# A change to a kernel

A Trainium2 kernel in raw Bass. Each change is traced through the code before it is run; then its result is given, and at the end why.

## The inputs

From the reference program:

~~~python
D_MODEL = 1024
BATCH = 1
SEQ = 512
DEPTH = 1
DEC_BATCH = 8
DEC_SEQ = 1
PAST_LEN = 4096
PAGE_SIZE = 128
W_SCONV = D_MODEL
K_SCONV = 3
W_CCONV = D_MODEL
K_CCONV = 31
D_IN_ALL = 3 * W_SCONV + 2 * W_CCONV + 2 * D_MODEL
N_EXPERTS = 64
TOP_K = 8
N_GROUPS = 8
TOPK_GROUPS = 4
D_EXPERT = D_MODEL // 4
D_SHARED = D_EXPERT
ROUTED_SCALE = 2.5
RMS_EPS = 1e-6
LN_EPS = 1e-5
kernel_name = "hybrid_gconv_conformer_moe_step"
_drawn_inputs = setup_inputs
def setup_inputs(seed: int = 0) -> dict:
    key = jax.random.key(seed)
    ks = list(jax.random.split(key, 40))
    nrm = lambda k, shape, s: jax.random.normal(k, shape, jnp.float32) * s
    L, D, E, F = DEPTH, D_MODEL, N_EXPERTS, D_EXPERT
    return {
        'x_prompt': nrm(ks[0], (BATCH, SEQ, D), 1.0),
        'x_sample': nrm(ks[1], (DEC_BATCH, DEC_SEQ, D), 1.0),
        'state_sconv': nrm(ks[2], (L, DEC_BATCH, K_SCONV - 1, W_SCONV), 1.0),
        'state_cconv': nrm(ks[3], (L, DEC_BATCH, K_CCONV - 1, W_CCONV), 0.5),
        'c_prompt': nrm(ks[4], (BATCH, D), 1.0),
        'c_sample': nrm(ks[5], (DEC_BATCH, D), 1.0),
        'w_ada': nrm(ks[6], (L, D, 6 * D), 0.5 * D ** -0.5),
        'b_ada': nrm(ks[7], (L, 6 * D), 0.02),
        'g_pre1': 1.0 + nrm(ks[8], (L, D), 0.02),
        'g_post1': 1.0 + nrm(ks[9], (L, D), 0.02),
        'g_pre2': 1.0 + nrm(ks[10], (L, D), 0.02),
        'g_post2': 1.0 + nrm(ks[11], (L, D), 0.02),
        'w_in': nrm(ks[12], (L, D, D_IN_ALL), D ** -0.5),
        'w_sconv': nrm(ks[13], (L, K_SCONV, W_SCONV), K_SCONV ** -0.5),
        'w_out_a': nrm(ks[14], (L, W_SCONV, D), W_SCONV ** -0.5),
        'w_cconv': nrm(ks[15], (L, K_CCONV, W_CCONV), K_CCONV ** -0.5),
        'b_cconv': nrm(ks[16], (L, W_CCONV), 0.02),
        'ln_g': 1.0 + nrm(ks[17], (L, W_CCONV), 0.02),
        'ln_b': nrm(ks[18], (L, W_CCONV), 0.02),
        'w_out_b': nrm(ks[19], (L, W_CCONV, D), W_CCONV ** -0.5),
        'b_out_b': nrm(ks[20], (L, D), 0.02),
        'w_o': nrm(ks[21], (L, D, D), D ** -0.5),
        'w_router': nrm(ks[22], (L, D, E), D ** -0.5),
        'e_bias': nrm(ks[23], (L, E), 0.01),
        'w1': nrm(ks[24], (L, E, D, F), D ** -0.5),
        'w3': nrm(ks[25], (L, E, D, F), D ** -0.5),
        'w2': nrm(ks[26], (L, E, F, D), F ** -0.5),
        'ws1': nrm(ks[27], (L, D, D_SHARED), D ** -0.5),
        'ws3': nrm(ks[28], (L, D, D_SHARED), D ** -0.5),
        'ws2': nrm(ks[29], (L, D_SHARED, D), D_SHARED ** -0.5),
    }
def setup_inputs(seed=0):
    import zlib
    import numpy as np
    out = dict(_drawn_inputs(seed))
    spreads = {}
    factors = {'g_post1': 3.122, 'g_post2': 8.0, 'ln_g': 5.758}
    for name, (base, spread) in spreads.items():
        noise = np.random.default_rng([zlib.crc32(name.encode()), seed]).standard_normal(out[name].shape)
        drawn = base * np.exp(spread * noise) if base else spread * noise
        out[name] = __import__('jax').numpy.asarray(drawn.astype(out[name].dtype))
    for name, factor in factors.items():
        out[name] = (out[name] * factor).astype(out[name].dtype)
    return out
~~~

## The kernel

This version passes the check below. Parts that the changes do not touch are left out, as marked.

~~~python
from contextlib import ExitStack
import concourse.bass as bass
from concourse import mybir
F32 = mybir.dt.float32
F32R = mybir.dt.float32r
F16 = mybir.dt.float16
I32 = mybir.dt.int32
U32 = mybir.dt.uint32
ALU = mybir.AluOpType
ACT = mybir.ActivationFunctionType
AX = mybir.AxisListType
ds = bass.ds
P = 128
RMS_EPS = 1e-6
LN_EPS = 1e-5
ROUTED_SCALE = 2.5
# ... lines 17 to 23 left out
):
    D = x_prompt.shape[2]
    NP = x_prompt.shape[1]
    NS = x_sample.shape[0]
    T = NP + NS
    HT = T // 2
    C = D // P
    KS, KC = w_sconv.shape[1], w_cconv.shape[1]
    E, FE = w1.shape[1], w1.shape[3]
    TT = (T + P - 1) // P
    LAST = T - (TT - 1) * P
    TOPK, NG, TOPG = 8, 8, 4
    EG = E // NG
    NSEQ = NS + 1
    STRIP = P // 2
    STRIPS = (T * TOPK + E * (STRIP - 1)) // STRIP
    STEPS = (STRIPS + 3) // 4 * 2
    JOBS = STEPS + 2
# ... lines 42 to 48 stand in the diff
        def sb(name, shape, dt=F32):
            return ctx.enter_context(nc.sbuf_tensor(name, shape, dt))
        def sem(name):
            return ctx.enter_context(nc.semaphore(name))
        SLOT = 6144
        RING = 4
        R = C * T
# ... lines 56 to 65 left out
        ring = sb("ring", [P, RING, SLOT])
        x_areas = parts(("xpad", 2 * R, F32), ("cv_lo", R, F32R), ("va_lo", R, F32R), ("m_lo", R, F32R))
        xe = parts(("before_xe", R + D, F32), ("xe", D, F32))[1][:, :].rearrange("p (c s) -> p c s", c=C)
        act5 = sb("act5", [P, 5 * R])
# ... lines 70 to 97 left out
        sbrow = act5[0:120, 4 * R:4 * R + 2 * D].rearrange("p (a d) -> p a d", a=2)
        o = 2 * R
        x1tok = act5[:, o:o + TT * D].rearrange("p (i d) -> p i d", i=TT)
        o += 2 * TT * D + 160
        hx = act5[:, o:o + 2 * D].rearrange("p (b d) -> p b d", b=2)
# ... lines 103 to 109 stand in the diff
            return xflat[:, n * RE:(n + 1) * RE].rearrange("p (i e) -> p i e", i=TT)
        score, tmpr = rt(0), rt(1)
        o = 2 * RE
        eq, eqm = (xflat[:, o + n * TOPK * E:o + (n + 1) * TOPK * E].rearrange("p (k e) -> p k e", k=TOPK) for n in range(2))
        o += 2 * TOPK * E
        sm = xflat[:, o:o + 13 * TT * 8].rearrange("p (n k) -> p n k", n=13)
        o += 9 * TT * 8
        assert o <= 2 * D
        o += 4 * TT * 8
        sel, selm, repl = (xflat[:, o + n * RE:o + (n + 1) * RE].rearrange("p (i e) -> p i e", i=TT) for n in range(3))
        rank1, place_of = sel, repl
# ... lines 121 to 131 stand in the diff
        ident = sb("ident", [P, P])
        avg = sb("avg", [P, P])
        upper = sb("upper", [P, P], F16)
        ones16 = sb("ones16", [P, P], F16)
        firstrow = sb("firstrow", [NSEQ, P])
        CG = 4
        fold = sb("fold", [P, NSEQ])
        eps = sb("eps", [P, 2])
# ... lines 140 to 153 left out
        grow = conv[0:NSEQ, 0:D]
        wr = conv[:, D:D + C * E].rearrange("p (k e) -> p k e", k=C)
        sg = sb("sg", [P, T])
        scr = sb("scr", [P, 4, T])
        ain, acs, abs_, vv = (scr[:, n, :] for n in range(4))
        rs = sb("rs", [P, T])
# ... lines 160 to 169 stand in the diff
        fold2 = tail[:, :, :].rearrange("p c n -> p (c n)")[:, 256:256 + E]
        w13 = [w6[:, a:a + 4096].rearrange("p (m n) -> p m n", m=2) for a in slot_at]
        w2raw = [w6[:, a + 4096:a + 6144].rearrange("p (k n) -> p k n", k=FT) for a in slot_at]
        ws13 = ring[:, 0, 0:4096].rearrange("p (m n) -> p m n", m=2)
# ... lines 174 to 177 left out
        iot = sb("iot", [P, P])
        tokp1 = sb("tokp1", [P, TT])
        valid = sb("valid", [P, TT])
        slotid = sb("slotid", [P, 1])
        ioti = cbuf(4).bitcast(I32)
        scT = parts(("scT", C * P // CG, F32))[0][:, :].rearrange("p (c s) -> p c s", c=C)
# ... lines 184 to 190 stand in the diff
        first_at, steps_of, used_by, half_of, few = (table[:, n, :] for n in range(5))
        gidx = sb("gidx", [P, 6], I32)
        sidx = sb("sidx", [P, 6], I32)
        red = sb("red", [P, 4])
        ps = ctx.enter_context(nc.psum_tensor("ps", [P, 8, 512], F32))
        V_ADA, V_PRE1, V_POST1, V_PRE2, V_SC, V_BC, V_LG, V_LB, V_OB = 0, 48, 56, 64, 72, 96, 104, 112, 120
        V_WC, V_SA, V_POST2 = 128, 376, 504
        consts = sem("consts")
        crow_in, vrow_in, x_in, st_in, late_in = (sem(n) for n in ("crow_in", "vrow_in", "x_in", "st_in", "late_in"))
        out_done = sem("out_done")
        w_big = [sem(f"w_big_{s}") for s in range(DEEP)]
        w2_in = [sem(f"w2_in_{s}") for s in range(DEEP)]
        spill = sem("spill")
        w_late = sem("w_late")
        w_raw = [sem(f"w_raw_{s}") for s in range(NU)]
        items_used = sem("items_used")
        dve_step = sem("dve_step")
        pool_step = sem("pool_step")
        names = ("w_hi w_lo ada_row arow_done ada_T h_dve va_hi_act va_lo_pool h_lo_dve cv_lo_dve m_lo_dve sg_done ain_done acs_done abs_done glu_done ada2_done u_done v_done va_done "
                 "pa_chain pool_chain "
# ... lines 211 to 229 stand in the diff
        block = ctx.enter_context(nc.Block())
        @block.sync
        def _(sp):
# ... lines 233 to 260 left out
            for k in range(3 * C):
                w = (w_out_a, w_out_b, w_o)[k // C]
# ... lines 263 to 268 stand in the diff
            sp.wait_ge(out_done, 16 * 6)
            sp.wait_ge(S["x1_dve"], C)
            def up_weights(e, slot):
                for w_, m in ((w1, 0), (w3, 1)):
                    sp.dma_start(w13[slot][:, m],
                                 w_[0, ds(e, 1), :, :].rearrange("a (p k) n -> p (a k n)", p=P)).then_inc(w_big[slot], 16)
            def down_weights(e, slot):
                sp.dma_start(w2raw[slot],
                             w2[0, ds(e, 1), :, :].rearrange("a (k p) n -> p (a k) n", p=P)).then_inc(w2_in[slot], 16)
# ... lines 278 to 284 left out
            sp.wait_ge(rows_out[0], 16 * 3)
            sp.wait_ge(rows_out[1], 16 * 2)
            up_weights(4, 5)
            down_weights(4, 5)
# ... lines 289 to 294 stand in the diff
                steps = sp.value_load(used_by[0:1, ds(before, 1)], min_val=1, max_val=STEPS)
                sp.wait_ge(S["ex3"], steps)
                passed()
                up_weights(e, slot)
                sp.wait_ge(S["ex_y"], steps + 1)
# ... lines 300 to 308 left out
            sp.wait_ge(S["ex_y"], steps + 1)
            passed()
            sp.dma_start(x1back[:, 0:TT - 1, :], x1_dram[0:NP, :].rearrange("(i p) d -> p i d", p=P)).then_inc(spill, 16)
            sp.dma_start(x1back[0:LAST, TT - 1, :], x1_dram[NP:T, :]).then_inc(spill, 16)
            steps = sp.value_load(used_by[0:1, E - 3:E - 2], min_val=1, max_val=STEPS)
# ... lines 314 to 339 stand in the diff
        @block.gpsimd
        def _(pool):
            n_step = [0]
            def link(ins):
                n_step[0] += 1
                ins.then_inc(pool_step, 1)
                pool.wait_ge(pool_step, n_step[0])
            for n in ("glu_done", "u_done", "va_done", "acs_done", "abs_done", "ain_done", "ada2_done", "v_done",
                      "m_done", "t_cp", "ex_yd", "ex_y"):
                pool.sem_inc(S[n], 1)
            pool.sem_inc(S["w_lo"], NU)
            pool.sem_inc(S["g_done"], 2)
            pool.sem_inc(S["m_chain"], 4)
            pool.sem_inc(S["yb_free"], 3)
            link(pool.memset(ident[:, :], 0.0))
            pool.affine_select(out=ident[:, :], in_=ident[:, :], compare_op=ALU.not_equal, fill=1.0, base=0,
                               pattern=[[-1, P]], channel_multiplier=1).then_inc(consts, 1)
            pool.memset(avg[:, :], 1.0 / D).then_inc(consts, 1)
            pool.memset(eps[:, 0:1], RMS_EPS).then_inc(consts, 1)
            pool.memset(eps[:, 1:2], LN_EPS).then_inc(consts, 1)
# ... lines 360 to 395 left out
            with pool.Fori(0, C // 2) as it:
                for jj in range(2):
                    j = it * 2 + jj
                    for i in range(NU):
                        f = NU * jj + i
                        split_lo(it * 14 + (f + 2), (i + 2) % NU, f % 2)
                        if i == 3:
# ... lines 403 to 405 left out
                            pool.tensor_tensor(up[:, KS - 1:], acs[:, 0:NP], ain[:, 0:NP], ALU.mult).then_inc(S["pool_chain"], 1)
                            pool.tensor_tensor(us[:, :, KS - 1], acs[:, NP:T], ain[:, NP:T], ALU.mult).then_inc(S["pool_chain"], 1)
# ... lines 408 to 411 left out
                            pool.tensor_copy(tail[:, ds(j, 1), 38:40].rearrange("p a n -> p (a n)"), up[:, NP:NP + 2]).then_inc(S["pool_chain"], 1)
                            pool.wait_ge(S["pool_chain"], j * 4 + 4)
                            pool.tensor_copy(tail[:, ds(j, 1), 40:48].rearrange("p a n -> p (a n)"), us[:, :, KS - 1]).then_inc(S["u_done"], 1)
                        if i == 5:
                            gated(j)
                        if jj == 1 and i in (2, 3, 4, 6):
                            with pool.If(it > C // 2 - 2):
                                for c in {2: (0, 1), 3: (2, 3), 4: (4, 5), 6: (6, 7)}[i]:
# ... lines 420 to 434 stand in the diff
                pool.tensor_copy(gidx[:, u:u + 1], idxT[:, ds(p, 1)]).then_inc(S["gcopy"], 1)
                pool.wait_ge(S["gcopy"], p + 1)
                wait_here()
# ... lines 438 to 443 stand in the diff
                pool.wait_ge(S["scopy"], p + 1)
# ... lines 445 to 451 stand in the diff
            def step(it, u, gone, first=False):
# ... lines 453 to 463 stand in the diff
                for u in range(2):
                    step(it, u, 0, True)
# ... lines 466 to 478 stand in the diff
                ins.then_inc(S[name], 1)
            act.dma_start(c_tok[0:1, :], c_prompt).then_inc(crow_in, 16)
            act.dma_start(c_tok[1:NSEQ, :], c_sample).then_inc(crow_in, 16)
# ... lines 482 to 498 left out
            act.dma_start(ebias[:, :], e_bias.to_broadcast([P, E])).then_inc(late_in, 16)
# ... lines 500 to 591 left out
            def silu(j):
                act.wait_ge(S["ln_dve"], j + 1)
                for dst in (s_hi, cv):
                    ins = act.activation(dst[:, j, :], cv[:, j, :], ACT.Silu, bias=vecs[:, V_LB + j:V_LB + j + 1],
                                         scale=vecs[:, V_LG + j:V_LG + j + 1])
# ... lines 597 to 662 left out
            for c in range(C):
                act.wait_ge(S["x1n_dve"], c + 1)
                mark(act.activation(hT[:, c, 0:NP], hT[:, c, 0:NP], ACT.Identity, bias=ada[:, 3, c, 0:1],
                                    scale=s1[:, c, 0:1]), "h2_act")
# ... lines 667 to 707 left out
            def first_rows(done):
                act.wait_ge(S["exT"], done)
                act.activation(flat(xe[:, 0:4, :]), ps[:, 0, :], ACT.Copy).then_inc(S["xe_act"], 1)
# ... lines 711 to 717 stand in the diff
            pairs = act.value_load(few[0:1, 0:1], min_val=E // 4, max_val=STEPS // 2)
            with act.Fori(0, pairs) as it:
                for u in range(2):
                    p = it * 2 + u
# ... lines 722 to 753 stand in the diff
            def link(ins, name=None, wait=True):
                key = name or "dve_step"
                counts[key] = counts.get(key, 0) + 1
                ins.then_inc(S[name] if name else dve_step, 1)
                if wait:
                    dve.wait_ge(S[name] if name else dve_step, counts[key])
            tt, ts, stt = dve.tensor_tensor, dve.tensor_scalar, dve.scalar_tensor_tensor
            def bc(ap, n):
                return ap.unsqueeze(len(ap.shape)).to_broadcast(list(ap.shape) + [n])
            dve.wait_ge(S["xrt_act"], 2)
            link(dve.reciprocal(rs[:, :], rs[:, :]))
            for c in range(C):
                link(tt(hT[:, c, :], xT[:, c, :], rs[:, :], ALU.mult), "xn_dve", wait=False)
# ... lines 767 to 787 left out
            with dve.Fori(0, C // 2) as it:
                for jj in range(2):
                    j = it * 2 + jj
                    n = [0]
                    def chain(ins):
                        n[0] += 1
                        ins.then_inc(S["pa_chain"], 1)
                        if n[0] > 1:
                            dve.wait_ge(S["pa_chain"], j * KA + (n[0] - 1))
                    def at(ap3):
                        return ap3.rearrange("p a n -> p (a n)")
# ... lines 799 to 806 left out
                    acc = [ps[:, 6, :], ps[:, 7, :]]
# ... lines 808 to 873 left out
            with dve.Fori(0, 2) as it:
                for jj in range(4):
# ... lines 876 to 884 left out
                    tt(mj, mj, gj, ALU.add).then_inc(S["m_done"], 1)
                    dve.wait_ge(S["m_done"], j + 10)
                    tt(m_lo[:, ds(j, 1), :].rearrange("p a t -> p (a t)"), mj, hj, ALU.subtract).then_inc(S["m_lo_dve"], 1)
            dve.wait_ge(S["tailrows_act"], 1)
            tt(fold2, ident[:, 0:E], ident[:, E:2 * E], ALU.add).then_inc(S["p2_dve"], 1)
# ... lines 890 to 896 left out
            for c in range(C + 1):
                if c < C:
                    stt(out=tT[:, c, 0:NP], in0=tT[:, c, 0:NP], scalar=ada[:, 2, c, 0:1], in1=rs[:, 0:NP],
                        op0=ALU.mult, op1=ALU.mult).then_inc(S["t_dve"], 1)
                if c > 0:
                    dve.wait_ge(S["t_dve"], c)
# ... lines 903 to 908 stand in the diff
            for c in range(C):
                link(tt(hT[:, c, 0:NP], xT[:, c, 0:NP], rs[:, 0:NP], ALU.mult), "x1n_dve", wait=False)
            for i in range(3, TT):
                n, b = (P if i < TT - 1 else LAST), (0, 2, 6, 0, 2)[i]
# ... lines 913 to 916 left out
            link(dve.memset(score[:, TT - 1, :], 0.5), "score0_dve")
            strips, incl, base1, one64, below = (e64[:, n, :] for n in range(5))
# ... lines 919 to 924 stand in the diff
            gs, g8, gi, gm, gneg, t8, wk8, wsum, wk9, val8 = (s8(n) for n in range(10))
            gi_u = s8(10).bitcast(U32)
            row_i = s8(11).bitcast(I32)
            place = s8(12).bitcast(I32)
            top = eq
            for i in range(TT):
                for q in range(NG):
                    link(dve.max(out=top[:, q, 8 * i:8 * i + 8], in_=sel[:, i, q * EG:(q + 1) * EG]),
                         wait=(i == TT - 1 and q == NG - 1))
            tops = top[:, :, 0:8 * TT].rearrange("p q (i r) -> p i q r", r=8)
            link(tt(gs, tops[:, :, :, 0], tops[:, :, :, 1], ALU.add))
            for i in range(TT):
                link(dve.max(out=g8[:, i, :], in_=gs[:, i, :]), wait=(i == TT - 1))
            link(dve.memset(g8[:, :, TOPG:8], -2 * NEG))
            for i in range(TT):
                link(dve.match_replace(out=gm[:, i, :], in_to_replace=g8[:, i, :], in_values=gs[:, i, :], imm_value=2 * NEG),
                     wait=(i == TT - 1))
# ... lines 942 to 946 left out
            for i in range(TT):
                link(dve.match_replace(out=repl[:, i, :], in_to_replace=t8[:, i, :], in_values=selm[:, i, :], imm_value=2 * NEG),
                     wait=(i == TT - 1))
# ... lines 950 to 952 left out
            dve.wait_ge(S["rank_pe"], 1)
# ... lines 954 to 962 left out
            for i in range(TT):
                link(dve.max(out=val8[:, i, :], in_=place_of[:, i, :]), wait=(i == TT - 1))
            link(ts(place, val8, -1.0, None, ALU.add))
            link(ts(row_i, place, P - 1, None, ALU.bitwise_and))
            link(dve.tensor_copy(g8, row_i))
            link(ts(row_i, place, 7, None, ALU.logical_shift_right))
# ... lines 969 to 985 stand in the diff
            link(ts(half_of, half_of, 1, None, ALU.logical_shift_right), wait=False)
            link(ts(used_by, used_by, 1, None, ALU.logical_shift_right), wait=False)
            link(ts(few, few, 2, None, ALU.logical_shift_right))
            link(ts(few[:, 1:2], few[:, 1:2], -2.0, None, ALU.add), wait=False)
# ... lines 990 to 997 stand in the diff
            link(ts(turn_of, first, 1.0, 43.0, ALU.add, ALU.mult))
            link(ts(turn_of, turn_of, 8, None, ALU.logical_shift_right))
            link(stt(out=beyond, in0=turn_of, scalar=-float(DEEP), in1=first, op0=ALU.mult, op1=ALU.add))
# ... lines 1001 to 1031 stand in the diff
            second_rows(2)
            pairs = dve.value_load(few[0:1, 0:1], min_val=E // 4, max_val=STEPS // 2)
# ... lines 1034 to 1071 stand in the diff
                ins.then_inc(S[name], 1)
            mm, tr = pe.matmul, pe.transpose
# ... lines 1074 to 1097 left out
            def conditioning(w, bank):
                for k in range(C):
                    at = k % CG * (P // CG)
# ... lines 1101 to 1123 left out
            for q in range(4):
                for c in range(2 * q, 2 * q + 2):
                    for a in range(2):
                        at = (c % 2) * W2 + a * 120
# ... lines 1128 to 1148 left out
            def ada_turn(s, rows):
                pe.wait_ge(S["arow_done"], rows)
                for n in range(4):
                    at = (4 * s + n) * NSEQ
# ... lines 1153 to 1229 left out
            for k in range(C):
                pe.wait_ge(S["h2_act"], k + 1)
                for h, (a, b) in enumerate(half):
                    at = k % 2 * E
# ... lines 1234 to 1263 left out
            pe.wait_ge(S["mask_dve"], 1)
# ... lines 1265 to 1277 left out
            shared_up(1, 0, 0)
            shared_up(1, 0, 1)
# ... lines 1280 to 1289 stand in the diff
            shared_up(1, 1, 1)
            pe.wait_ge(S["sh_ev"], 3)
# ... lines 1292 to 1320 left out
            def expert(e, u, turn):
# ... lines 1322 to 1325 left out
                with pe.If(steps > 0):
                    with pe.Fori(0, steps) as n:
# ... lines 1328 to 1332 left out
                        pe.wait_ge(S["xe_act"], p + 1)
                        pe.wait_ge(S["xe_dve"], p + 1)
# ... lines 1335 to 1342 left out
                        pe.wait_ge(S["ex_yd"], p + 2)
                        down_products(down).then_inc(S["ex_y"], 1)
                        pe.reg_add(at_step, at_step, 1)
            with pe.Fori(0, E // DEEP) as g:
                for u in range(DEEP):
                    expert(g * DEEP + u, u, g)
# ... lines 1349 to 1390 stand in the diff
def kernel(**inputs):
    import numpy as _np
# ... lines 1393 to 1408 left out
~~~

## The check

Each version is built for the chip and then run in the instruction-level simulator with its race detector on. The run must end, and the outputs must be finite and agree with the reference within bounds. A version can fail by a data race, a semaphore race, a deadlock, NaN or inf, wrong values, a read of memory that it has not written, or a refusal by the build. The simulator fills memory that was never written with NaN and refuses most reads of bytes that still belong to an earlier tile.

## Change 1, to the kernel above

~~~diff
--- before.py
+++ after.py
@@ -42,7 +42,9 @@
     FT = FE // P
     assert T % 2 == 0 and FT == 2 and C == 8 and LAST == NS and E == 64 and NP % P == 0
     h2_rows = nc.dram_tensor("h2_rows", (T, D), F32, kind="Internal").ap()
-    y_rows = nc.dram_tensor("y_rows", (T * TOPK, D), F32, kind="Internal").ap()
+    YR = 2 * T + P
+    y_rows = nc.dram_tensor("y_rows", (YR, D), F32, kind="Internal").ap()
+    gate_rows = nc.dram_tensor("gate_rows", (T, E), F32, kind="Internal").ap()
     x1_dram = nc.dram_tensor("x1_dram", (T, D), F32, kind="Internal").ap()
     ctx = ExitStack()
     with ctx:
@@ -103,7 +105,6 @@
         assert o + 2 * D <= 5 * R
         hflat = act5[:, R:2 * R]
         yb = hflat[:, 2 * D:4 * D].rearrange("p (b d) -> p b d", b=2)
-        diag = hflat[:, 0:D].rearrange("p (b k m) -> p b k m", b=2, k=4)
         xflat = act5[:, 0:R]
         RE = TT * E
         def rt(n):
@@ -121,11 +122,20 @@
         o += 3 * RE
         e64 = xflat[:, o:o + 8 * E].rearrange("p (n e) -> p n e", n=8)
         o += 8 * E
-        assert o <= R
+        half_sel, est_rhs, est = xflat[:, o:o + P], xflat[:, o + P:o + P + JOBS], xflat[:, o + P + JOBS:o + P + 2 * JOBS]
+        o += P + 2 * JOBS
+        side = xflat[:, o:o + 4]
+        o += 4
+        gates_in, gate_col, gate_pick = xflat[:, o:o + 2 * E].rearrange("p (b e) -> p b e", b=2), xflat[:, o + 2 * E:o + 2 * E + 2], \
+            xflat[:, o + 2 * E + 2:o + 3 * E + 2]
+        o += 3 * E + 2
+        assert o <= R, o
+        zeros = act5[:, R:R + YR]
+        assert YR * D == 8 * P * YR
         o = 2 * R
-        yk = [t.rearrange("p (k d) -> p k d", k=4)
-              for t in (ring[:, 0, 0:4 * D], ring[:, 3, 0:4 * D], act5[:, o:o + 4 * D], act5[:, o + 4 * D:o + 8 * D])]
-        accb = [ring[:, s_, (4 + b) * D:(5 + b) * D] for s_ in (0, 3) for b in range(2)]
+        yk = [t.rearrange("p (a d) -> p a d", a=2) for t in (ring[:, 2, 2 * D:4 * D], ring[:, 0, 0:2 * D], ring[:, 0, 2 * D:4 * D],
+                                                             ring[:, 3, 0:2 * D], ring[:, 3, 2 * D:4 * D])]
+        accb = [ring[:, s_, (4 + b) * D:(5 + b) * D] for s_ in (0, 2, 3) for b in range(2)]
         G2, G2s = act5[:, o + 8 * D:o + 9 * D], act5[0:NS, o + 9 * D:o + 10 * D]
         x1back = ring[:, 1, 0:TT * D].rearrange("p (i d) -> p i d", i=TT)
         ws2_back = ring[:, 2, 0:2048].rearrange("p (k n) -> p k n", k=FT)
@@ -160,10 +170,10 @@
         tail = sb("tail", [P, C, 48])
         sflat = scr[:, :, :].rearrange("p n t -> p (n t)")
         one_of = act5[:, 2 * R + TT * D:2 * R + (2 * TT + 1) * D]
-        NA, NB = TOPK * P // 2, TOPK * JOBS
+        NA, NB = TOPK * P // 2, TOPK * JOBS // 2
         oneA = one_of[:, 0:TT * NA].bitcast(F16).rearrange("p (i k n) -> p i k n", i=TT, k=TOPK)
-        oneB = one_of[:, TT * NA:TT * (NA + NB)].bitcast(F16).rearrange("p (i k a n) -> p i k a n", i=TT, k=TOPK, a=2)
-        oneE = eqm.rearrange("p k e -> p (k e)")[:, 0:NB // 2].bitcast(F16).rearrange("p (k n) -> p k n", k=TOPK)
+        oneB = one_of[:, TT * NA:TT * (NA + NB)].bitcast(F16).rearrange("p (i k n) -> p i k n", i=TT, k=TOPK)
+        oneE = eqm.rearrange("p k e -> p (k e)")[:, 0:NB].bitcast(F16).rearrange("p (k n) -> p k n", k=TOPK)
         assert TT * (NA + NB) <= TT * D + 160
         xg = sflat[:, 0:D]
         esil, eact = sg[:, 0:256], rs[:, 0:256]
@@ -184,7 +194,6 @@
         mask16 = sb("mask16", [P, TT, E], F16)
         def s8(n):
             return sm[:, n, :].rearrange("p (i k) -> p i k", k=8)
-        gates = sb("gates", [P, TT, TOPK])
         idxT = sb("idxT", [P, JOBS], I32)
         rowT = sb("rowT", [P, JOBS], I32)
         table = sb("table", [1, 5, E], I32)
@@ -211,19 +220,20 @@
                  "vecs_pe vecs_act cT_pe cT_act xT_pe xT_act xs_pe xs_act xsq_act xstat_pe xrt_act stB_pe stB_act csilu_act "
                  "s1_dve xn_dve h_act h_s_dve tails_pe tailrows_act p2_dve g2_pe G2_act "
                  "mean_pe cen_dve lrt_act ln_dve s_act x1_dve x1n_dve h2_act h2_s_dve logits_pe "
-                 "lt_act score0_dve score_s_act mask_dve rank_pe idx_dve table_dve late_chain t_dve "
+                 "lt_act score0_dve score_s_act mask_dve rank_pe idx_dve table_dve zeroed gd_dve side_dve picked col_dve t_dve "
                  "g_done m_done m_chain t_cp stat_mm sqd idx_ab idx_mm hx_T hx_done "
                  "x1t_T x1t_done x1t_dve sh_mm sh_ev sh_act "
                  "exT xe_act xe_dve ex1 ex3 ex_sil ex_mul exA ea_act "
                  "ex_y ex_yd gcopy scopy passed yb_free es_dve es_pe y_there "
-                 "diag_act yacc fin_sq fin_rt fin_out").split()
+                 "y01_pool yacc fin_sq fin_rt fin_rc fin_out").split()
         S = {n: sem(n) for n in names}
         rows_out = [sem(f"rows_out{b}") for b in range(2)]
         xg_in = sem("xg_in")
         y_out = [sem(f"y_out{b}") for b in range(2)]
-        yk_in = [[sem(f"yk_in{b}_{q}") for q in range(2)] for b in range(4)]
+        yk_in = [sem(f"yk_in{n}") for n in range(TT)]
+        zero_out, gates_out = sem("zero_out"), sem("gates_out")
+        gates_got = [sem(f"gates_got{b}") for b in range(2)]
         order = (TT - 1,) + tuple(range(TT - 1))
-        LA = 7
         def flat(ap):
             return ap.rearrange("p c t -> p (c t)")
         half = [(0, HT), (HT, T)]
@@ -263,6 +273,10 @@
                 sp.wait_ge(S["w_lo"], 56 + k + (1 if k < 4 else 4))
                 sp.dma_start(raw[k % 4], w_src(w, k % C * P, P)).then_inc(w_raw[k % 4], 16)
             sp.wait_ge(items_used, 72)
+            sp.wait_ge(S["zeroed"], 1)
+            flat_rows = y_rows.rearrange("r d -> (r d)").rearrange("(p n) -> p n", p=P)
+            for n in range(8):
+                sp.dma_start(flat_rows[:, n * YR:(n + 1) * YR], zeros).then_inc(zero_out, 16)
             for m, w in enumerate((ws1, ws3)):
                 sp.dma_start(ws13[:, m].rearrange("p (k n) -> p k n", k=C), w_src(w, 0, FE)).then_inc(w_late, 16)
             sp.wait_ge(items_used, 80)
@@ -289,6 +303,9 @@
             sp.wait_ge(S["sh_mm"], 2 * FT)
             up_weights(5, 0)
             down_weights(5, 0)
+            sp.wait_ge(S["gd_dve"], 1)
+            sp.dma_start(gate_rows[0:NP, :].rearrange("(i p) e -> p i e", p=P), selm[:, 0:TT - 1, :]).then_inc(gates_out, 16)
+            sp.dma_start(gate_rows[NP:T, :], selm[0:LAST, TT - 1, :]).then_inc(gates_out, 16)
             sp.wait_ge(S["table_dve"], 1)
             def refill(e, before, u):
                 slot = (u + 1) % DEEP
@@ -314,26 +331,17 @@
             sp.wait_ge(S["ex_y"], steps + 1)
             passed()
             sp.dma_start(ws2_back, w_src(ws2, 0, D)).then_inc(w_late, 16)
-            y_tok = y_rows.rearrange("(t k) d -> t k d", k=TOPK)
-            def rows_back(n):
+            y_tok = y_rows[0:2 * T].rearrange("(t a) d -> t a d", a=2)
+            sp.wait_ge(S["y_there"], 1)
+            for n in range(TT):
                 i = order[n]
                 rows = P if i < TT - 1 else LAST
-                if n >= 2:
-                    sp.wait_ge(S["yacc"], n - 1)
-                for q in range(2):
-                    for h in range(2):
-                        b, k = 2 * (n % 2) + h, 4 * h + 2 * q
-                        sp.dma_start(yk[b][0:rows, 2 * q:2 * q + 2, :], y_tok[i * P:i * P + rows, k:k + 2, :]).then_inc(yk_in[b][q], 16)
-            sp.wait_ge(S["y_there"], 1)
-            rows_back(0)
-            rows_back(1)
+                sp.dma_start(yk[n][0:rows], y_tok[i * P:i * P + rows]).then_inc(yk_in[n], 16)
             for n in range(TT):
                 i = order[n]
-                if n + 2 < TT:
-                    rows_back(n + 2)
                 sp.wait_ge(S["fin_out"], n + 1)
                 dst = y_prompt[0, i * P:(i + 1) * P, :] if i < TT - 1 else y_sample.rearrange("n a d -> (n a) d")
-                sp.dma_start(dst, accb[2 + n % 2][0:P if i < TT - 1 else LAST, :]).then_inc(rows_out[n % 2], 16)
+                sp.dma_start(dst, accb[n][0:P if i < TT - 1 else LAST, :]).then_inc(rows_out[n % 2], 16)
             sp.wait_ge(out_done, 16 * 6)
             sp.wait_ge(rows_out[0], 16 * 6)
             sp.wait_ge(rows_out[1], 16 * 4)
@@ -420,15 +428,18 @@
                                     va_rest(c)
             for n in range(58, 80):
                 split_lo(n, (n - 56) % 4, n % 2)
-            for f in range(FT):
+            pool.wait_ge(S["m_lo_dve"], C)
+            pool.memset(zeros, 0.0).then_inc(S["zeroed"], 1)
+            def shared_gated(f):
                 pool.wait_ge(S["sh_ev"], 2 * f + 2)
                 pool.tensor_tensor(scr[:, 2 + f, :], sg[:, :], rs[:, :], ALU.mult).then_inc(S["sh_act"], 1)
+            shared_gated(0)
             pool.wait_ge(rows_out[0], 16 * 3)
             pool.wait_ge(rows_out[1], 16 * 2)
             pool.wait_ge(S["idx_dve"], 1)
             last_row, last_y = pool.alloc_register("last_row"), pool.alloc_register("last_y")
             pool.reg_mov(last_row, T - 1)
-            pool.reg_mov(last_y, T * TOPK - 1)
+            pool.reg_mov(last_y, YR - 1)
             def wait_here():
                 pool.sem_inc(S["passed"], 1)
             def gather(p, u):
@@ -438,6 +449,10 @@
                 pool.indirect_dma_start(out=xg, out_offset=None, in_=h2_rows,
                                         in_offset=bass.IndirectOffsetOnAxis(ap=gidx[:, u:u + 1], axis=0),
                                         bounds_check=last_row, oob_is_err=False).then_inc(xg_in, 16)
+            def gather_gates(p, u):
+                pool.indirect_dma_start(out=gates_in[:, u, :], out_offset=None, in_=gate_rows,
+                                        in_offset=bass.IndirectOffsetOnAxis(ap=gidx[:, u:u + 1], axis=0),
+                                        bounds_check=last_row, oob_is_err=False).then_inc(gates_got[u], 16)
             def scatter(p, u):
                 pool.wait_ge(S["ex_yd"], p + 3)
                 pool.tensor_copy(sidx[:, u:u + 1], rowT[:, ds(p, 1)]).then_inc(S["scopy"], 1)
@@ -445,7 +460,7 @@
                 wait_here()
                 pool.indirect_dma_start(out=y_rows, out_offset=bass.IndirectOffsetOnAxis(ap=sidx[:, u:u + 1], axis=0),
                                         in_=yb[:, u, :], in_offset=None,
-                                        bounds_check=last_y, oob_is_err=False).then_inc(y_out[u], 16)
+                                        bounds_check=last_y, oob_is_err=True, compute_op=ALU.add).then_inc(y_out[u], 16)
             def rows_gone(u, gone):
                 pool.wait_ge(y_out[u], gone)
                 pool.sem_inc(S["yb_free"], 1)
@@ -453,11 +468,20 @@
                 p = it * 2 + u
                 pool.wait_ge(S["exT"], p * 2 + 2)
                 gather(p + 1, 1 - u)
+                if not first or p > 0:
+                    pool.wait_ge(S["col_dve"], p)
+                    wait_here()
+                gather_gates(p + 1, 1 - u)
+                if not first or p > 2:
+                    rows_gone(1 - u, gone + 16 * u)
                 if not first or it > 0:
                     scatter(p - 2, u)
-                if not first or p > 2:
-                    rows_gone(1 - u, gone + 16 * u)
             gather(0, 0)
+            pool.wait_ge(S["side_dve"], 1)
+            pool.wait_ge(gates_out, 32)
+            wait_here()
+            gather_gates(0, 0)
+            shared_gated(1)
             pool.wait_ge(S["table_dve"], 1)
             more = pool.value_load(few[0:1, 1:2], min_val=E // 4 - 2, max_val=STEPS // 2 - 2)
             for it in range(2):
@@ -466,13 +490,18 @@
             with pool.Fori(0, more) as it:
                 for u in range(2):
                     step(it + 2, u, it * 16 + 16)
+            rows_gone(1, more * 16 + 16)
             scatter(more * 2 + 2, 0)
-            rows_gone(1, more * 16 + 16)
+            pool.wait_ge(y_out[0], more * 16 + 32)
+            wait_here()
             scatter(more * 2 + 3, 1)
             for b in range(2):
                 pool.wait_ge(y_out[b], more * 16 + 32)
                 wait_here()
             pool.sem_inc(S["y_there"], 1)
+            for n in range(1, TT):
+                pool.wait_ge(yk_in[n], 16)
+                pool.tensor_tensor(accb[n], yk[n][:, 0, :], yk[n][:, 1, :], ALU.add).then_inc(S["y01_pool"], 1)
         @block.scalar
         def _(act):
             def mark(ins, name):
@@ -711,7 +740,9 @@
             def evict(p, u):
                 act.wait_ge(S["ex_y"], p + 1)
                 act.wait_ge(S["yb_free"], p + 1)
-                act.activation(yb[:, 1 - u, :], ps[:, 4:6, :].rearrange("p b n -> p (b n)"), ACT.Copy).then_inc(S["ex_yd"], 1)
+                act.wait_ge(S["col_dve"], p + 1)
+                act.activation(yb[:, 1 - u, :], ps[:, 4:6, :].rearrange("p b n -> p (b n)"), ACT.Copy,
+                               scale=gate_col[:, 1 - u:2 - u]).then_inc(S["ex_yd"], 1)
             first_rows(1)
             act.wait_ge(S["sh_act"], 2)
             act.wait_ge(S["table_dve"], 1)
@@ -722,32 +753,23 @@
                     evict(p, u)
                     act.wait_ge(S["ex1"], p + 1)
                     act.activation(esil, ps[:, 2, 0:256], ACT.Silu).then_inc(S["ex_sil"], 1)
-                    first_rows(p * 2 + 3)
                     act.wait_ge(S["exA"], p + 1)
                     act.activation(flat(eactT), ps[:, 6, 0:256], ACT.Copy).then_inc(S["ea_act"], 1)
+                    first_rows(p * 2 + 3)
             evict(pairs * 2, 0)
             preload(ACT.Sqrt)
-            act.wait_ge(S["late_chain"], LA * TT)
             act.wait_ge(S["g2_pe"], 1)
             mark(act.activation(G2, ps[:, 0:2, :].rearrange("p b n -> p (b n)"), ACT.Copy), "G2_act")
             mark(act.activation(G2s, ps[0:NS, 2:4, :].rearrange("p b n -> p (b n)"), ACT.Copy), "G2_act")
-            def diagonals(n):
-                if n >= 2:
-                    act.wait_ge(S["stat_mm"], 3 * C + n - 1)
-                for k in range(4):
-                    ins = act.activation(diag[:, n % 2, k, :], ident[:, :], ACT.Copy, scale=gates[:, order[n], k:k + 1])
-                mark(ins, "diag_act")
-            diagonals(0)
-            diagonals(1)
             for n in range(TT):
                 rows = P if order[n] < TT - 1 else LAST
-                if 2 <= n + 1 < TT:
-                    diagonals(n + 1)
                 act.wait_ge(S["yacc"], n + 1)
-                act.activation(accb[2 + n % 2][0:rows, :], accb[n % 2][0:rows, :], ACT.Square,
+                act.activation(accb[TT][0:rows, :], accb[n][0:rows, :], ACT.Square,
                                accum_out=red[0:rows, 1:2]).then_inc(S["fin_sq"], 1)
                 act.wait_ge(S["fin_sq"], n + 1)
-                act.activation(red[0:rows, 2:3], red[0:rows, 1:2], ACT.Sqrt, bias=eps[0:rows, 0:1], scale=1.0 / D).then_inc(S["fin_rt"], 1)
+                if n > 0:
+                    act.wait_ge(S["fin_rc"], n)
+                act.activation(side[0:rows, 0:1], red[0:rows, 1:2], ACT.Sqrt, bias=eps[0:rows, 0:1], scale=1.0 / D).then_inc(S["fin_rt"], 1)
         @block.vector
         def _(dve):
             counts = {}
@@ -903,6 +925,7 @@
                     tt(xT[:, c - 1, :], xT[:, c - 1, :], tT[:, c - 1, :], ALU.add).then_inc(S["x1_dve"], 1)
             dve.wait_ge(S["lrt_act"], 6)
             link(dve.reciprocal(rs[:, :], rs[:, :]))
+            dve.wait_ge(zero_out, 128)
             link(tt(smp[:, :, :], xT[:, :, NP:T], rs[:, NP:T].unsqueeze(1).to_broadcast([P, C, NS]), ALU.mult))
             link(tt(smp[:, :, :], smp[:, :, :], s1[:, :, 1:NSEQ], ALU.mult))
             link(tt(hT[:, :, NP:T], smp[:, :, :], ada[:, 3, :, 1:NSEQ], ALU.add), "h2_s_dve")
@@ -919,6 +942,17 @@
             strip_i = e64[:, 5, :].bitcast(I32)
             first_strip = red[:, 0:1]
             link(dve.memset(one64, 1.0))
+            half_i, odd_i = gate_pick[:, 0:1].bitcast(I32), gate_pick[:, 1:2].bitcast(I32)
+            link(dve.tensor_copy(odd_i, slotid[:, 0:1]))
+            link(ts(half_i, odd_i, 1, None, ALU.logical_shift_right), wait=False)
+            link(ts(odd_i, odd_i, 1, None, ALU.bitwise_and))
+            link(dve.tensor_copy(side[:, 0:1], half_i), wait=False)
+            link(dve.tensor_copy(side[:, 1:2], odd_i))
+            link(ts(half_sel, iot[:, :], P / 2 - 0.5, side[:, 1:2], ALU.is_gt, ALU.is_equal), wait=False)
+            link(ts(side[:, 2:3], slotid[:, 0:1], P / 2 - 0.5, -2.0, ALU.is_gt, ALU.add))
+            link(stt(out=side[:, 3:4], in0=slotid[:, 0:1], scalar=2.0 * T, in1=side[:, 2:3], op0=ALU.add, op1=ALU.subtract))
+            link(dve.memset(gates_in, 0.0), wait=False)
+            link(dve.memset(gate_col, 0.0), "side_dve")
             dve.wait_ge(S["score_s_act"], 2)
             dve.wait_ge(late_in, 32)
             link(tt(sel, score, ebias[:, :].unsqueeze(1).to_broadcast([P, TT, E]), ALU.add))
@@ -969,17 +1003,17 @@
             link(dve.tensor_copy(gi, row_i))
             for i in range(TT):
                 link(tt(oneE, iot[:, 0:JOBS].unsqueeze(1).to_broadcast([P, TOPK, JOBS]), bc(gi[:, i, :], JOBS), ALU.is_equal))
-                ts(oneB[:, i, :, 0, :], oneE, tokp1[:, i:i + 1], None, ALU.mult)
-                link(tt(oneB[:, i, :, 1, :], oneE, bc(iot[:, 0:TOPK], JOBS), ALU.mult), wait=False)
+                link(ts(oneB[:, i], oneE, tokp1[:, i:i + 1], None, ALU.mult), wait=False)
                 tt(oneA[:, i], iot[:, :].unsqueeze(1).to_broadcast([P, TOPK, P]), bc(g8[:, i, :], P), ALU.is_equal).then_inc(S["idx_ab"], 1)
                 dve.wait_ge(dve_step, counts["dve_step"])
             link(ts(below, incl, 1.0 / STRIP, slotid[:, 0:1], ALU.mult, ALU.is_le))
             link(dve.tensor_reduce(first_strip, below, AX.X, ALU.add))
-            link(ts(first_strip, first_strip, E - 1.0, None, ALU.min), "es_dve")
+            link(ts(first_strip, first_strip, E - 1.0, None, ALU.min))
+            link(ts(est_rhs, iot[:, 0:JOBS], side[:, 0:1], first_strip, ALU.is_equal, ALU.mult), "es_dve")
             dve.wait_ge(S["idx_mm"], 1)
             link(ts(idxT[:, :], ps[:, 7, 0:JOBS], -1.0, None, ALU.add), "idx_dve")
             unused = eq.rearrange("p k e -> p (k e)")[:, 0:JOBS]
-            link(ts(unused, ps[:, 7, 0:JOBS], 0.5, 1e6, ALU.is_lt, ALU.mult), wait=False)
+            link(ts(unused, ps[:, 7, 0:JOBS], 0.5, side[:, 3:4], ALU.is_lt, ALU.mult), wait=False)
             link(ts(half_of, incl[0:1, :], 1.0 / STRIP, None, ALU.mult), wait=False)
             link(ts(used_by, incl[0:1, :], 1.0 / STRIP, 1.0, ALU.mult, ALU.add), wait=False)
             link(ts(few, incl[0:1, E - 1:E].to_broadcast([1, E]), 1.0 / STRIP, 3.0, ALU.mult, ALU.add))
@@ -990,8 +1024,8 @@
             link(dve.tensor_copy(steps_of[:, 0:1], half_of[:, 0:1]), wait=False)
             link(tt(steps_of[:, 1:E - 1], half_of[:, 1:E - 1], half_of[:, 0:E - 2], ALU.subtract), wait=False)
             link(stt(out=steps_of[:, E - 1:E], in0=few[:, 0:1], scalar=2.0, in1=half_of[:, E - 2:E - 1], op0=ALU.mult, op1=ALU.subtract), wait=False)
-            link(stt(out=unused, in0=ps[:, 7, 0:JOBS], scalar=float(TOPK), in1=unused, op0=ALU.mult, op1=ALU.add))
-            link(stt(out=rowT[:, :], in0=ps[:, 7, JOBS:2 * JOBS], scalar=-float(TOPK), in1=unused, op0=ALU.add, op1=ALU.add), wait=False)
+            link(ts(unused, unused, side[:, 2:3], None, ALU.add))
+            link(stt(out=rowT[:, :], in0=ps[:, 7, 0:JOBS], scalar=2.0, in1=unused, op0=ALU.mult, op1=ALU.add), wait=False)
             dve.wait_ge(S["es_pe"], 1)
             turn_of, beyond = strip_i[0:1, :], below[0:1, :]
             first = ps[0:1, 6, 3 * P:4 * P].rearrange("a (p two) -> a p two", two=2)[:, :, 0]
@@ -1001,31 +1035,21 @@
             link(ts(one64[0:1, :], beyond, RING - 1.5, 2.0 * R, ALU.is_gt, ALU.mult))
             link(ts(beyond, beyond, 1.0, float(SLOT), ALU.add, ALU.mult))
             link(tt(first_at, beyond, one64[0:1, :], ALU.add), "table_dve")
-            tile_no = dve.alloc_register("tile_no")
-            dve.reg_mov(tile_no, 0)
-            def token_tile(i, u):
-                n = [(0, 3)[u]]
-                eight = wsum[:, 1, :]
-                def chain(ins, wait=True):
-                    n[0] += 1
-                    ins.then_inc(S["late_chain"], 1)
-                    if wait:
-                        dve.wait_ge(S["late_chain"], i * LA + n[0])
-                def at(ap):
-                    return ap[:, ds(i, 1), :].rearrange("p a n -> p (a n)")
-                def of_all(ap):
-                    return at(ap).unsqueeze(1).to_broadcast([P, TOPK, E])
-                if u > 0:
-                    dve.wait_ge(S["late_chain"], i * LA + n[0])
-                if u == 0:
-                    chain(tt(eq, of_all(place_of), bc(at(val8), E), ALU.is_equal))
-                    chain(tt(eqm, eq, of_all(score), ALU.mult))
-                    chain(dve.tensor_reduce(eight, eqm, AX.X, ALU.add), wait=False)
-                else:
-                    chain(dve.tensor_reduce(wsum[:, 0, 0:1], eight, AX.X, ALU.add))
-                    chain(dve.reciprocal(wsum[:, 0, 1:2], wsum[:, 0, 0:1]))
-                    chain(tt(eight, eight, wsum[:, 0, 1:2].to_broadcast([P, TOPK]), ALU.mult))
-                    chain(ts(at(gates), eight, ROUTED_SCALE, None, ALU.mult), wait=False)
+            link(dve.tensor_copy(est, ps[:, 7, P:P + JOBS]), wait=False)
+            link(tt(selm, score, mask16[:, :, :], ALU.mult))
+            total = wsum[:, 0, 0:TT]
+            link(dve.tensor_reduce(total, selm, AX.X, ALU.add))
+            link(ts(total, total, 1e-30, None, ALU.max))
+            link(dve.reciprocal(total, total))
+            link(ts(total, total, ROUTED_SCALE, None, ALU.mult))
+            link(tt(selm, selm, bc(total, E), ALU.mult), "gd_dve")
+            def gate_of_place(p, u):
+                dve.wait_ge(gates_got[u], it * 16 + 16)
+                dve.wait_ge(S["ex_yd"], p + 1)
+                stt(out=gate_pick[:, 0:E], in0=iot[:, 0:E], scalar=est[:, ds(p, 1)], in1=gates_in[:, u, :],
+                    op0=ALU.is_equal, op1=ALU.mult).then_inc(S["picked"], 1)
+                dve.wait_ge(S["picked"], p + 1)
+                dve.tensor_reduce(gate_col[:, u:u + 1], gate_pick[:, 0:E], AX.X, ALU.add).then_inc(S["col_dve"], 1)
             def second_rows(done):
                 dve.wait_ge(S["exT"], done)
                 dve.tensor_copy(flat(xe[:, 4:8, :]), ps[:, 1, :]).then_inc(S["xe_dve"], 1)
@@ -1034,38 +1058,35 @@
             with dve.Fori(0, pairs) as it:
                 for u in range(2):
                     p = it * 2 + u
-                    with dve.If(it < TT):
-                        tile = dve.snap(tile_no, min_val=0, max_val=TT - 1)
-                        token_tile(tile, u)
-                        if u:
-                            dve.reg_add(tile_no, tile_no, 1)
+                    gate_of_place(p, u)
                     dve.wait_ge(S["ex_sil"], p + 1)
                     dve.wait_ge(S["ex3"], p + 1)
                     tt(eact, esil, ps[:, 3, 0:256], ALU.mult).then_inc(S["ex_mul"], 1)
                     second_rows(p * 2 + 4)
+            def sums(n):
+                rows = P if order[n] < TT - 1 else LAST
+                if n == 0:
+                    dve.wait_ge(yk_in[0], 16)
+                    link(tt(accb[0][0:rows], yk[0][0:rows, 0, :], yk[0][0:rows, 1, :], ALU.add))
+                else:
+                    dve.wait_ge(S["y01_pool"], n)
+                dve.wait_ge(S["stat_mm"], 3 * C + n + 1)
+                f = (4, 6, 0, 2, 4)[n]
+                tt(accb[n][0:rows], accb[n][0:rows], ps[0:rows, f:f + 2, :].rearrange("p b n -> p (b n)"), ALU.add).then_inc(S["yacc"], 1)
+            sums(0)
             for n in range(TT):
                 i = order[n]
                 rows = P if i < TT - 1 else LAST
-                acc = accb[n % 2][0:rows, :]
-                if n >= 2:
-                    dve.wait_ge(rows_out[n % 2], 16 * (n // 2 + 3 - n % 2))
-                b = 2 * (n % 2) + 1
-                dve.wait_ge(yk_in[b][0], 16 * (n // 2 + 1))
-                link(ts(acc, yk[b][0:rows, 0, :], gates[0:rows, i, 4:5], None, ALU.mult))
-                for k in range(5, TOPK):
-                    if k == 6:
-                        dve.wait_ge(yk_in[b][1], 16 * (n // 2 + 1))
-                    link(stt(out=acc, in0=yk[b][0:rows, k - 4, :], scalar=gates[0:rows, i, k:k + 1], in1=acc, op0=ALU.mult, op1=ALU.add))
-                dve.wait_ge(S["stat_mm"], 3 * C + n + 1)
-                f = (4, 6, 0, 2, 4)[n]
-                tt(acc, acc, ps[0:rows, f:f + 2, :].rearrange("p b n -> p (b n)"), ALU.add).then_inc(S["yacc"], 1)
+                acc = accb[n][0:rows]
+                if n + 1 < TT:
+                    sums(n + 1)
                 if n == 0:
                     dve.wait_ge(S["G2_act"], 2)
                     dve.wait_ge(spill, 16 * TT + 32)
                 dve.wait_ge(S["fin_rt"], n + 1)
-                link(dve.reciprocal(red[0:rows, 2:3], red[0:rows, 2:3]))
-                link(stt(out=acc, in0=acc, scalar=red[0:rows, 2:3], in1=(G2 if i < TT - 1 else G2s)[0:rows, :], op0=ALU.mult, op1=ALU.mult))
-                tt(accb[2 + n % 2][0:rows, :], acc, x1back[0:rows, i, :], ALU.add).then_inc(S["fin_out"], 1)
+                link(dve.reciprocal(side[0:rows, 1:2], side[0:rows, 0:1]), "fin_rc")
+                link(stt(out=acc, in0=acc, scalar=side[0:rows, 1:2], in1=(G2 if i < TT - 1 else G2s)[0:rows, :], op0=ALU.mult, op1=ALU.mult))
+                tt(acc, acc, x1back[0:rows, i, :], ALU.add).then_inc(S["fin_out"], 1)
         @block.tensor
         def _(pe):
             def mark(ins, name):
@@ -1280,10 +1301,11 @@
             for i in range(TT):
                 pe.wait_ge(S["idx_ab"], i + 1)
                 for k in range(TOPK):
-                    ins = mm(ps[:, 7, 0:2 * JOBS], oneA[:, i, k, :], oneB[:, i, k, :, :].rearrange("p a n -> p (a n)"), start=(i == 0 and k == 0),
+                    ins = mm(ps[:, 7, 0:JOBS], oneA[:, i, k, :], oneB[:, i, k, :], start=(i == 0 and k == 0),
                              stop=(i == TT - 1 and k == TOPK - 1))
             ins.then_inc(S["idx_mm"], 1)
             pe.wait_ge(S["es_dve"], 1)
+            mm(ps[:, 7, P:P + JOBS], half_sel, est_rhs, start=True, stop=True)
             mm(ps[0:1, 6, 3 * P:4 * P], red[:, 0:1], ident[:, :], start=True, stop=True).then_inc(S["es_pe"], 1)
             pe.wait_ge(S["sh_ev"], 2)
             shared_up(1, 1, 0)
@@ -1349,42 +1371,31 @@
             for u in range(E % DEEP):
                 expert(E // DEEP * DEEP + u, u, E // DEEP)
             pairs = pe.value_load(few[0:1, 0:1], min_val=E // 4, max_val=STEPS // 2)
-            pe.wait_ge(S["xe_act"], pairs * 2 + 1)
-            pe.wait_ge(S["xe_dve"], pairs * 2 + 1)
-            for h in range(2):
-                mm(ps[:, h, :], firstrow[:, :], grow[:, h * 512:(h + 1) * 512], start=True, stop=True)
-            for h in range(2):
-                ins = mm(ps[0:NS, 2 + h, :], ident[0:NSEQ, 1:NSEQ], grow[:, h * 512:(h + 1) * 512], start=True, stop=True)
-            mark(ins, "g2_pe")
             def shared_down(n):
                 i = order[n]
                 rows = P if i < TT - 1 else LAST
                 f = (4, 6, 0, 2, 4)[n]
                 for h in range(2):
                     for k in range(FT):
-                        mm(ps[0:rows, f + h, :], scr[:, 2 + k, i * P:i * P + rows], ws2_back[:, k, h * 512:(h + 1) * 512],
-                           start=(k == 0), stop=False)
+                        ins = mm(ps[0:rows, f + h, :], scr[:, 2 + k, i * P:i * P + rows], ws2_back[:, k, h * 512:(h + 1) * 512],
+                                 start=(k == 0), stop=(k == FT - 1))
+                return ins
+            pe.wait_ge(S["xe_act"], pairs * 2 + 1)
+            pe.wait_ge(S["xe_dve"], pairs * 2 + 1)
             pe.wait_ge(w_late, 16 * C + 48)
             pe.wait_ge(S["ex_yd"], pairs * 2 + 2)
-            shared_down(0)
-            shared_down(1)
+            for n in range(2):
+                mark(shared_down(n), "stat_mm")
+            for h in range(2):
+                mm(ps[:, h, :], firstrow[:, :], grow[:, h * 512:(h + 1) * 512], start=True, stop=True)
+            for h in range(2):
+                ins = mm(ps[0:NS, 2 + h, :], ident[0:NSEQ, 1:NSEQ], grow[:, h * 512:(h + 1) * 512], start=True, stop=True)
+            mark(ins, "g2_pe")
             pe.wait_ge(S["G2_act"], 2)
-            shared_down(2)
-            shared_down(3)
-            for n in range(TT):
-                rows = P if order[n] < TT - 1 else LAST
+            for n in range(2, TT):
                 if n == 4:
                     pe.wait_ge(S["yacc"], 1)
-                    shared_down(4)
-                pe.wait_ge(S["diag_act"], n + 1)
-                f, b = (4, 6, 0, 2, 4)[n], 2 * (n % 2)
-                for k in range(4):
-                    if k % 2 == 0:
-                        pe.wait_ge(yk_in[b][k // 2], 16 * (n // 2 + 1))
-                    for h in range(2):
-                        ins = mm(ps[0:rows, f + h, :], diag[0:rows, n % 2, k, 0:rows], yk[b][0:rows, k, h * 512:(h + 1) * 512],
-                                 start=False, stop=(k == 3))
-                mark(ins, "stat_mm")
+                mark(shared_down(n), "stat_mm")
 _INS = ['x_prompt', 'x_sample', 'state_sconv', 'state_cconv', 'c_prompt', 'c_sample', 'w_ada', 'b_ada',
         'g_pre1', 'g_post1', 'g_pre2', 'g_post2', 'w_in', 'w_sconv', 'w_out_a', 'w_cconv', 'b_cconv', 'ln_g', 'ln_b',
         'w_out_b', 'b_out_b', 'w_o', 'w_router', 'e_bias', 'w1', 'w3', 'w2', 'ws1', 'ws3', 'ws2']
~~~

### Trace

1. Hunks, in order.
 - DRAM: `y_rows` shrinks to YR rows, and `gate_rows` is new.
 - Views: `diag` goes. `half_sel`, `est_rhs`, `est`, `side`, `gates_in`, `gate_col`, `gate_pick`, `zeros` are new views of `act5`. `yk`, `accb`, `oneB` are resized, and `gates` goes.
 - Semaphores: `zeroed`, `gd_dve`, `side_dve`, `picked`, `col_dve`, `y01_pool`, `fin_rc`, `zero_out`, `gates_out`, `gates_got`. `late_chain` and `diag_act` go.
 - SP: eight zero stores, gate stores, one row load per tile.
 - Pool: memset of `zeros`, gate gathers, accumulating scatters, four adds.
 - ACT: `evict` waits on `col_dve` and scales; diagonals go.
 - DVE: side constants, gates, `gate_of_place`, `sums`.
 - PE: narrower index product, a new product into bank 7, `shared_down` ends its own groups.

2. Sizes. T = 520, TT = 5, R = 4160, E = 64, STRIPS = 128, STEPS = 64, JOBS = 66, YR = 1168. The offset in `xflat` runs: score and tmpr 640, eq and eqm to 1664, sm to 2184, three masks to 3144, e64 to 3656, half_sel/est_rhs/est to 3916, side to 3920, gates to 4114. That is at most 4160, so the assert holds. `gate_pick` has 64 columns, from o+130 to o+194. For `zeros`, YR*D = 1168*1024 equals 8*128*1168, so eight pieces cover `y_rows` exactly.

3. Are the zero stores finished before their bytes are reused? Pool writes `zeros` after `m_lo_dve` reaches 8, SP stores after `zeroed`, and DVE has `dve.wait_ge(zero_out, 128)` (8*16) ahead of the `hT` writes. Scatters come much later. Which buffer holds the high half of m is decided in left-out lines, so that read stays open.

4. Do the side constants overwrite a live `xT`? The new columns lie in 3656 to 4114, chunk 7. DVE writes them after its own tile loop `for i in range(3, TT)`; `one64` in chunk 6 is already written at the same point. The deciding waits are in left-out lines 913 to 916. Nothing printed shows a fault.

5. Gates. `selm = score * mask16`, row sums clamped at 1e-30, reciprocal, times 2.5, then `gd_dve`. SP waits `gd_dve`, stores twice into `gates_out`; Pool waits 32 before the first gate gather. Each increment is matched.

6. New product on PE: `pe.wait_ge(S["es_dve"], 1)`, then `mm(ps[:, 7, P:P + JOBS], half_sel, est_rhs, ...)`. On DVE, `es_dve` is raised by the `est_rhs` line, and only afterwards come `idxT` from `ps[:, 7, 0:JOBS]`, `unused` from it, and `rowT` from it. Does any wait hold PE until those reads end? None is printed: PE needs only `es_dve`. Columns 0 to 65 and 128 to 193 are disjoint, so no byte is shared, but bank and quadrants are the same. The Trainium skill's PSUM page says a TensorE write beside a VectorE read of one bank and quadrant collides even at disjoint columns. This is a real hazard, depending on the two streams overlapping in time. It stays open as a second candidate.

7. Scatter order. Step p=3: `rows_gone(0, 16)` then scatter(1, 1). Step p=4, it=0 in the second loop: gone = 16, `rows_gone(1, 16)` then scatter(2, 0). Step p=5: `rows_gone(0, 32)`, scatter(3, 1). Each accumulating store follows the previous one's full count. At the end `rows_gone(1, more*16+16)`, scatter, `y_out[0]` at more*16+32, scatter. The accumulates are serialized, and unused rows are sent to spare rows past 2T.

8. `evict`, first trips. `ex_y` and `ex_yd` begin at 1 through Pool's opening increments, `yb_free` at 3. `col_dve` is in none of those lists; its only increment is the `tensor_reduce` in `gate_of_place`, once per p.
 - p=0: DVE waits `gates_got[0]` 16 and `ex_yd` 1 (met by the opening increment), reduces, `col_dve` = 1. ACT's `evict(0, 0)` waits `ex_y` 1, `yb_free` 1, `col_dve` 1, then reads `gate_col[:, 1]`, which the memset made 0. It raises `ex_yd` to 2.
 - p=1: DVE waits `ex_yd` 2, `col_dve` = 2; `evict(1, 1)` reads column 0, the gate of job 0.
 - Pool step p waits `col_dve` p before it overwrites the gate buffer of job p-1, and the gate gather for p+1 is issued before scatter(p-2), so the cycle of DVE, ACT and Pool is open in the loop.

9. Middle and last trips. With pairs = 16 there are jobs 0 to 31. p=31: DVE needs `ex_yd` 32, which 1 plus evicts 0 to 30 gives, and `col_dve` becomes 32. `evict(31, 1)` needs 32 and goes.

10. After the loop ACT runs `evict(pairs * 2, 0)`, that is p = 32. Its waits: `ex_y` 33, where 1+32 = 33 is met. `yb_free` 33: 3 opening, 1 at p=3, 2*14 in the loop, 1 after it, 33 met. `col_dve` 33: DVE's loop is `dve.Fori(0, pairs)` with two calls each, 32 in all. Could another line supply the missing one? `side_dve` and `picked` are separate names; the opening list, printed in full, lacks `col_dve`; left-out lines are unchanged and belong to code where the name did not exist. The wait for 33 is never met, for any value of pairs (2*pairs against 2*pairs+1).

11. What hangs behind it: `ex_yd` stops at 33, Pool's last scatter needs p+3 = (2*pairs-1)+3 = 34, PE waits for `ex_yd` 34 before `shared_down`, `y_there` is never raised, and SP never loads rows back.

12. Tail, briefly. `sums(1..4)` wait `y01_pool`; bank 4 is rewritten for n=4 only after `yacc` 1; `side` column 0 is rewritten after `fin_rc` n. These counts agree but are not reached.

13. Weighing. The bank 7 meeting of step 6 comes earlier in the run but depends on timing and on bank-level reporting. The missing `col_dve` increment in step 10 is certain on every schedule. The forecast is a hang at ACT's last evict, with a bank conflict as the rival.

Verdict before the run: it deadlocks (chance of passing: 4 in 100).

### Result

The version failed with a data race.

~~~text
PsumBankConflict: PSUM bank conflict (core 0): DVE READ(ps) and the earlier PE WRITE(ps) both use PSUM bank 7, partitions 0-31, and nothing orders them: the earlier instruction is PE instruction #4359 and engine DVE is only synchronized with PE instructions through #4358.
Prior Instruction I-5759 :  PE Matmult wait:S[es_dve]>=1 out=[dt.float32@ps_set+3712:[[4096, 128], [1, 66]]] in=[dt.float32@act5_set+3784:[[20800, 128], [1, 66]], dt.float32@act5_set+3656:[[20800, 128], [1, 128]]] start_tensor_calc=True stop_tensor_calc=True tile_size=(128, 128) tile_position=(0, 0) 
Current Instruction I-3238 : DVE TensorScalarPtr wait:S[idx_mm]>=1 out=[dt.int32@idxT_set:[[66, 128], [1, 66]]] in=[dt.float32@ps_set+3584:[[4096, 128], [1, 66]], -1] op0=AluOpType.add reverse0=False op1=AluOpType.bypass reverse1=False apply_transpose=False is_tensor_scalar_addr=False is_scalar_tensor_tensor=False is_tensor_tensor_scan=False negate_second_output=False  update:S[idx_dve]++1
~~~

## Trying a fix

Step 6 found it: PE #4359, waiting only for `es_dve`, writes bank 7 at `P:P + JOBS`; DVE's `idxT` read, waiting for `idx_mm`, is synchronized only through #4358. `es_pe` must precede all three reads. Step 10's missing `col_dve` increment is mended too.

~~~diff
--- before.py
+++ after.py
@@ -354,5 +354,5 @@
                 pool.wait_ge(pool_step, n_step[0])
             for n in ("glu_done", "u_done", "va_done", "acs_done", "abs_done", "ain_done", "ada2_done", "v_done",
-                      "m_done", "t_cp", "ex_yd", "ex_y"):
+                      "m_done", "t_cp", "ex_yd", "ex_y", "col_dve"):
                 pool.sem_inc(S[n], 1)
             pool.sem_inc(S["w_lo"], NU)
@@ -470,5 +470,5 @@
                 gather(p + 1, 1 - u)
                 if not first or p > 0:
-                    pool.wait_ge(S["col_dve"], p)
+                    pool.wait_ge(S["col_dve"], p + 1)
                     wait_here()
                 gather_gates(p + 1, 1 - u)
@@ -1012,4 +1012,5 @@
             link(ts(est_rhs, iot[:, 0:JOBS], side[:, 0:1], first_strip, ALU.is_equal, ALU.mult), "es_dve")
             dve.wait_ge(S["idx_mm"], 1)
+            dve.wait_ge(S["es_pe"], 1)
             link(ts(idxT[:, :], ps[:, 7, 0:JOBS], -1.0, None, ALU.add), "idx_dve")
             unused = eq.rearrange("p k e -> p (k e)")[:, 0:JOBS]
@@ -1027,5 +1028,4 @@
             link(ts(unused, unused, side[:, 2:3], None, ALU.add))
             link(stt(out=rowT[:, :], in0=ps[:, 7, 0:JOBS], scalar=2.0, in1=unused, op0=ALU.mult, op1=ALU.add), wait=False)
-            dve.wait_ge(S["es_pe"], 1)
             turn_of, beyond = strip_i[0:1, :], below[0:1, :]
             first = ps[0:1, 6, 3 * P:4 * P].rearrange("a (p two) -> a p two", two=2)[:, :, 0]
~~~

Both products precede `es_pe`, and `es_dve` is raised before DVE waits, so the moved wait closes the conflict without a cycle. With one opening increment, `evict(p)` waits for the reduction of job p-1, and the last wait, 2*pairs + 1, is met. Pool's wait rises by one to protect `gates_in`. The remaining risk is a hidden fault, such as reuse of `gidx` beside a gate gather or a view over live data. Chance of passing: 66 in 100.

The patched version failed with a data race.

~~~text
RaceCondition: Single-core race (core 0)
WRITE(red) without proper synchronization with prior op READ(red) which is Activation instruction #585, but this WRITE is only synchronized with Activation instructions through #584.
Prior Instruction I-1818 : ACT Activation wait:S[fin_sq]>=1 out=[dt.float32@act5_set+3916:[[20800, 8], [1, 1]]] in=[dt.float32@red_set+1:[[4, 8], [1, 1]], dt.float32@eps_set:[[2, 8], [1, 1]], 0.0009765625, 0] func=ActivationFunctionType.Sqrt  update:S[fin_rt]++1
Current Instruction I-1820 : ACT Activation wait:S[yacc]>=2 out=[dt.float32@ring_set+23552:[[24576, 128], [1, 1024]], dt.float32@red_set+1:[[4, 128], [1, 1]]] in=[dt.float32@ring_set+5120:[[24576, 128], [1, 1024]], 0, 1, 0] func=ActivationFunctionType.Square  update:S[fin_sq]++1
~~~

### A second try, on top of the first

The first fault is gone: the run passes bank 7 and the last evict and reaches the tail, where another fault shows. ACT #585, the Sqrt of n=0, reads `red[0:rows, 1:2]` on 8 partitions. The n=1 Square writes that column as its accumulator on 128, after `yacc` 2, and is ordered only through #584. `sums(n + 1)` now precedes DVE's `fin_rt` wait, so `yacc` 2 no longer implies that the Sqrt ended. The `fin_rc` wait, which the change placed between Square and Sqrt, comes too late for `red`. The Square must follow the previous Sqrt. DVE raises `fin_rc` n after waiting for `fin_rt` n, so moving this wait ahead of the Square covers the `red` read and still protects `side`, for every n from 1 to 4, without a new semaphore.

~~~diff
--- before.py
+++ after.py
@@ -765,9 +765,9 @@
                 rows = P if order[n] < TT - 1 else LAST
                 act.wait_ge(S["yacc"], n + 1)
+                if n > 0:
+                    act.wait_ge(S["fin_rc"], n)
                 act.activation(accb[TT][0:rows, :], accb[n][0:rows, :], ACT.Square,
                                accum_out=red[0:rows, 1:2]).then_inc(S["fin_sq"], 1)
                 act.wait_ge(S["fin_sq"], n + 1)
-                if n > 0:
-                    act.wait_ge(S["fin_rc"], n)
                 act.activation(side[0:rows, 0:1], red[0:rows, 1:2], ACT.Sqrt, bias=eps[0:rows, 0:1], scale=1.0 / D).then_inc(S["fin_rt"], 1)
         @block.vector
~~~

`fin_rc` n follows `fin_rt` n, so each later Square is ordered after the Sqrt that read `red`. No cycle arises: DVE raises `fin_rc` n after `sums(n)` and needs only the previous Sqrt. The later counts agree: `yacc` 5, `fin_out` 5, and `rows_out` 96 and 64. What remains is an unseen value error or a late ring overlap, which lowers confidence somewhat. Chance of passing: 83 in 100.

The patched version passed the check.

The last patch is one hunk, and the run before it differs in nothing else, so the two runs bear out the `red` order by themselves. The hunks of the first patch hold the bank 7 order and the `col_dve` counts. The patched version was not run on a chip. The second try says that DVE "needs only the previous Sqrt" for `fin_rc`, which leaves something out: for `fin_rc` 1, DVE also waits for `G2_act` 2 and for `spill`. ACT raises `G2_act` ahead of its tile loop and SP starts the `spill` loads before it waits for `y_there`, so neither wait makes a cycle. The last patch cures the `red` fault. It gives up the overlap of Square n with the reciprocal of n-1; `act.wait_ge(S["fin_rt"], n)` before the Square, with the `fin_rc` wait left in place, would also order the `red` accesses. The first patch makes the `idxT` read wait for both `es_pe` products.

## Why change 1 failed

Step 6 and the tries explain both races. The rule for the first comes from the message and the Trainium skill's PSUM page: two engines in one bank and the same partitions need an order, even at disjoint columns. Before the change PE wrote only bank 6 between its `es_dve` wait and its `es_pe` increment, so DVE's reads of bank 7 had nothing to meet there. The later reads for `unused` and `rowT` also stood before the `es_pe` wait, so they were exposed too. A chip could be harmed: the PSUM page reports error 1004 and wrong data in colliding reads when the accesses overlap in time. No chip was run.

The second race has its own rule: an accumulator output is a write, and it must be ordered after the last read of its column, here even on one engine. Before the change the yacc increment for n=1 stood behind DVE's `fin_rt` wait for n=0, and so behind the Sqrt.

The trace in hindsight. Step 6 found the exact pair and left it "open as a second candidate". Step 13 then ranked it below the hang because it "depends on timing and on bank-level reporting". That was the error. The checker asks whether anything orders the two accesses, and step 6 had already noted that no printed wait does. The pair also stands before `table_dve`, which the job loops wait for, so it is met long before ACT's last `evict(pairs * 2, 0)`.

The hang of step 10 counts correctly: `col_dve` reaches 2*pairs and the last evict asks for 2*pairs + 1. No run showed it, since the race stopped the first simulation and the first try already supplied the missing increment. The patched version starts `col_dve` at 1 and moves the Pool wait to p + 1 to match.

Step 12 said of the tail that "These counts agree". They do, but it checked `side` column 0 and not `red`, which the Square of the next tile overwrites.

To carry over. When a change puts a new matmul into a PSUM bank, check that every read or write by another engine in that bank and quadrant is ordered with it, even at disjoint columns. An unordered pair early in the program outranks a certain hang later on. When a change moves work ahead of a wait, check every buffer that the wait protected, accumulator outputs included.
